# A change to a kernel

A Trainium2 kernel in raw Bass. Each change is traced through the code before it is run; then its result is given, and at the end why.

## The inputs

From the reference program:

~~~python
D_MODEL = 1024
BATCH = 1
SEQ = 512
DEPTH = 1
MIX_WIDTH = D_MODEL
SSM_WIDTH = MIX_WIDTH // 2
SSM_GROUP = 16
SSM_GROUPS = SSM_WIDTH // SSM_GROUP
SSM_STATE = 64
ATTN_WIDTH = MIX_WIDTH - SSM_WIDTH
HEAD_DIM = 64
N_Q_HEADS = ATTN_WIDTH // HEAD_DIM
N_KV_HEADS = 2
Q_PER_KV = N_Q_HEADS // N_KV_HEADS
KV_WIDTH = N_KV_HEADS * HEAD_DIM
IN_WIDTH = SSM_WIDTH + ATTN_WIDTH + 2 * KV_WIDTH
WINDOW = 128
BLOCK = 128
ROPE_DIM = HEAD_DIM // 4
ROPE_THETA = 500000.0
D_FF = -(-8 * D_MODEL // (3 * 256)) * 256
NORM_EPS = 1e-6
DT_MIN = 1e-3
DT_MAX = 1e-1
MASK_VALUE = -1e30
DEPTH_2 = 2
N_MIXERS = 2
N_ATTN_LAYERS = (DEPTH_2 + 1) // 2
N_HGRN_LAYERS = DEPTH_2 // 2
ATTN_HEAD_DIM = 64
ATTN_HEADS = D_MODEL // ATTN_HEAD_DIM
DILATED_PATTERNS = ((128, 1), (512, 4), (2048, 16))
N_GROUPS = len(DILATED_PATTERNS)
ROPE_THETA_2 = 10000.0
HGRN_EXPAND = 128
HGRN_HEADS = D_MODEL // HGRN_EXPAND
HGRN_DK = HGRN_EXPAND
HGRN_DV = D_MODEL // HGRN_HEADS
HGRN_CHUNK = 64
def setup_inputs(seed=0):
    out = dict(first_inputs(seed))
    for name, value in second_inputs(seed + 1).items():
        if name != "x":
            out[name + "_2"] = value
    return out
def setup_inputs(seed=0):
    import zlib
    import numpy as np
    out = dict(_drawn_inputs(seed))
    spreads = {}
    factors = {'ssm_lambda_re': 200.0,
     'b_glu': 5.164,
     'attn_sinks': 7.005,
     'hgrn_norm_g_2': 67.866,
     'lb_logits_2': 8.0,
     'ssm_lambda_im': 35.104,
     'ssm_log_dt': 40.856,
     'ssm_b_re': 48.376,
     'ssm_b_im': 48.768,
     'ssm_c_re': 48.768,
     'ssm_c_im': 48.928}
    for name, (base, spread) in spreads.items():
        noise = np.random.default_rng([zlib.crc32(name.encode()), seed]).standard_normal(out[name].shape)
        drawn = base * np.exp(spread * noise) if base else spread * noise
        out[name] = __import__('jax').numpy.asarray(drawn.astype(out[name].dtype))
    for name, factor in factors.items():
        out[name] = (out[name] * factor).astype(out[name].dtype)
    return out
~~~

## The kernel

This version passes the check below. Parts that the changes do not touch are left out, as marked.

~~~python
from contextlib import ExitStack
import numpy as np
import concourse.bass as bass
from concourse import mybir
P = 128
T = 512
D = 1024
DC = D // P
TB = T // P
CLASSES = 4
assert CLASSES == TB
HALF = 512
# ... lines 13 to 43 left out
        self.before = before
# ... lines 45 to 66 left out
STAGES = plan()
# ... lines 68 to 72 left out
def build(nc, w, x_in, gains_in, lam_in, sink_in, bc_in, c_in, pos_in, iota_in, const_in, freq_in, mask_in, rope2_in,
# ... lines 74 to 171 left out
    root = extra("root", [T])
# ... lines 173 to 191 left out
    o_far = at("o_far", where["root"], [2, TB, 66])
# ... lines 193 to 211 left out
    ps = nc.alloc_psum_tensor("ps", [P, 8, T], f32)
    SUM, MEAN, ROW = 7, 6, 6
    O_LAST = 4
    SPREAD_MEAN = 4
# ... lines 216 to 218 left out
    root4, rstd4, mean4, var4 = (by_token[:, n, :] for n in range(4))
# ... lines 220 to 227 left out
    LN = [(f"{kind}_{part}_{layer}", 8) for layer in "ah" for part in ("mix", "ffn") for kind in ("out", "res")]
    YB = counts([("glu", 4), ("w_out", 8), ("res_mix", 8), ("ffn", 8), ("res_ffn", 8)] + LN)
    HB = counts([("0", FFN1_PARTS[0]), ("1", FFN1_PARTS[1])] +
                [(f"{layer}{n}", FFN2_PART) for layer in "ah" for n in range(2)])
    SUMS = [("pre_mix", 8), ("ssm", 4), ("attn", 0), ("post_mix", 1), ("pre_ffn", 8), ("post_ffn", 1)]
    for part in ("mix_a", "ffn_a"):
        SUMS += [("mean_" + part, 0), ("var_" + part, 8)]
    SUMS += [(f"head{n}", 1) for n in range(HG_HEADS)]
    for part in ("mix_h", "ffn_h"):
        SUMS += [("mean_" + part, 0), ("var_" + part, 8)]
    SB = counts(SUMS)
    SK = {name: k for k, (name, _) in enumerate(SUMS)}
    SK_ROOT = counts([(name, 0 if name.startswith("mean") else 1) for name, _ in SUMS])
    ACCS = [("post_mix", "w_out"), ("post_ffn", "ffn"), ("mean_mix_a", "out_mix_a"), ("mean_ffn_a", "out_ffn_a"),
            ("mean_mix_h", "out_mix_h"), ("mean_ffn_h", "out_ffn_h")]
    ACC = {name: k for k, (name, _) in enumerate(ACCS)}
    MEANS = {name: k for k, (name, _) in enumerate(ACCS[2:])}
    PR = {name: k for k, name in enumerate(
        ["lr", "dt", "z", "k", "f", "e", "two_k", "em1", "mag", "th", "r", "r_turn", "r_hi", "r_lo", "sin", "sin_half",
         "c1", "am1", "ai", "den", "nr", "ni", "fr", "fi", "t0", "t1", "mag2", "mag4"])}
    def sem(name):
        return nc.alloc_semaphore(name)
    raw_ready = [sem("raw_ready0"), sem("raw_ready1")]
    whi_ready = sem("whi_ready")
    half_hi, half_lo = sem("half_hi"), sem("half_lo")
    wlo_ready = sem("wlo_ready")
    tile_done = sem("tile_done")
    tile_free = {e: sem("tile_free_" + e) for e in ("dve", "act")}
    xhi_ready = sem("xhi_ready")
    xlo_ready = sem("xlo_ready")
    y_ready = sem("y_ready")
    merge_ready = sem("merge_ready")
    gate_scaled = sem("gate_scaled")
    silu_ready = sem("silu_ready")
    hid_pre = sem("hid_pre")
    hid_half = sem("hid_half")
    hid_ready = sem("hid_ready")
    sq_ready = sem("sq_ready")
    sq_used = sem("sq_used")
    acc_ready = sem("acc_ready")
    acc_summed = sem("acc_summed")
# ... lines 269 to 274 stand in the diff
    rstd_spread = sem("rstd_spread")
    mean4_ready = sem("mean4_ready")
    mean_spread = sem("mean_spread")
    x_ready = [sem("x_ready0"), sem("x_ready1")]
    gains_ready = sem("gains_ready")
    consts_ready = sem("consts_ready")
    small_ready = sem("small_ready")
    row_ready, row_turned = sem("row_ready"), sem("row_turned")
    eps_ready = sem("eps_ready")
    mask_ready = sem("mask_ready")
    turn_ready = sem("turn_ready")
    sines_ready = sem("sines_ready")
    rope_ang = sem("rope_ang")
    rope_ready = sem("rope_ready")
    pads_zero = sem("pads_zero")
    ab_ready, ca_ready = sem("ab_ready"), sem("ca_ready")
    lw_done, lw_ready = sem("lw_done"), sem("lw_ready")
    kt_done, kt_ready, kt_zero = sem("kt_done"), sem("kt_ready"), sem("kt_zero")
    angle_ready, table_ready = sem("angle_ready"), sem("table_ready")
    bu_done = sem("bu_done")
    bu_free = sem("bu_free")
    v_ready = sem("v_ready")
    yssm_done = sem("yssm_done")
    pre_gelu = sem("pre_gelu")
    gate_ready = sem("gate_ready")
    vt1_done, vt1_ready = sem("vt1_done"), sem("vt1_ready")
    kr1_swap, kr1_ready = sem("kr1_swap"), sem("kr1_ready")
    qr1_swap, qr1_ready = sem("qr1_swap"), sem("qr1_ready")
    s1_done = sem("s1_done")
    max1_ready = sem("max1_ready")
    p1_ready = sem("p1_ready")
    p1t_done, p1t_ready = sem("p1t_done"), sem("p1t_ready")
    o1_done, o1_ready = sem("o1_done"), sem("o1_ready")
    o1t_done, o1_scaled = sem("o1t_done"), sem("o1_scaled")
    h_back = sem("h_back")
    vt2_done = sem("vt2_done")
    rot_ready = sem("rot_ready")
# ... lines 312 to 316 left out
    far_ready = sem("far_ready")
    mix_half, mix_exp = sem("mix_half"), sem("mix_exp")
    sums_sent = sem("sums_sent")
    last_far = [sem(f"last_far{hh}") for hh in range(2)]
    joined = sem("joined")
    o2_done, o2_ready = sem("o2_done"), sem("o2_ready")
    o2t_done = sem("o2t_done")
    rope2_ready = sem("rope2_ready")
    hm_ready = sem("hm_ready")
    lb_half, lb_exp = sem("lb_half"), sem("lb_exp")
    dec_ready = sem("dec_ready")
    a_done, a_ready = sem("a_done"), sem("a_ready")
    ht_done, ht_ready = sem("ht_done"), sem("ht_ready")
    kv_done, st_ready = sem("kv_done"), sem("st_ready")
    oh_done, oh_ready = sem("oh_done"), sem("oh_ready")
    out_done = sem("out_done")
    LAST = STAGES["down_h1"]
    SMALL = 9
    PAIRED = ("gate_up0", "up_a0", "up_h0")
    OUT_PAIRED = ("attn_out", "hgrn_out")
    PAIR_ORDER = ((0, 0), (0, 1), (1, 0), (1, 1), (0, 2), (0, 3), (0, 4), (1, 2), (0, 5), (0, 6), (1, 3), (0, 7), (1, 4),
                  (1, 5), (1, 6), (1, 7))
    TRIPLE_ORDER = ((0, 0), (0, 1), (1, 0), (0, 2), (1, 1), (0, 3), (1, 2), (0, 4), (1, 3), (0, 5), (0, 6), (1, 4), (0, 7),
                    (1, 5), (1, 6), (1, 7))
    W_IN_BANKS = (0, 1, 4, 5)
    TURN_FROM = 4
    GLU_BANKS = (0, 1, 2, 1)
    BLOCKS1 = [(b, min(b, 1) + 1) for b in range(TB)]
    STEPS1 = [(i, hh, b, n) for i in range(2) for hh in range(2) for b, n in BLOCKS1]
    Q1_BANKS = (4, 5, 1, 2)
    GLU_PER_STEP = [2] * 8 + [3] * 5 + [1, 0, 0]
    GLU_FROM = np.cumsum([0] + GLU_PER_STEP).tolist()
    GATES1 = {5: 0, 9: 1, 12: 2, 15: 3}
    SPLITS1 = {1: 0, 6: 1, 8: 2, 13: 3}
    SQUARES1 = {7: 0, 10: 1, 14: 2}
    SSM_SUM = 0
# ... lines 353 to 358 stand in the diff
        return (DC - 1, st.kc - 6 if st.body[0] == 1 else st.kc - 2)
    def joins(p, j):
        return j == 3 and not (isinstance(p, int) and p == 1)
    def widest(st):
        return max(st.body) * st.kc * P
    def next_width(st, c):
        own = c < len(st.body) - 1 or st.trips > 1
        after = [s for s in STAGES.values() if s.before is st] if c == len(st.body) - 1 else []
        return max([widest(st)] * own + [widest(s) for s in after])
    def first(i):
        return isinstance(i, int) and i == 0
    def four_banks(st, t):
        return ((st.tile0 % 2, (st.tile0 + 1) % 2, 2, 3))[t % 4]
    def pair_bank(st, p, sub, j):
        return four_banks(st, j) if first(p) else (st.tile0 + 9 * sub + j) % 2
    def bank_of(st, t):
        return four_banks(st, t) if st.name in PAIRED + OUT_PAIRED else (st.tile0 + t) % 2
    def read_before(before, st, t):
        return max((u + 1 for u in range(before.tiles) if bank_of(before, u) == bank_of(st, t)), default=0)
    def run(eng, st, body):
        if st.trips == 1:
            body(0, False)
        elif st is LAST:
            with eng.Fori(0, st.trips - 1) as i:
                body(i, False)
            body(st.trips - 1, True)
        else:
            with eng.Fori(0, st.trips) as i:
                body(i, False)
    with nc.Block() as block:
        @block.sync
        def _(sp):
            def load_x():
                for half in range(2):
                    sp.dma_start(x_raw[:, 4 * half:4 * half + 4, :], x_in[:, 4 * half:4 * half + 4, :]) \
                      .then_inc(x_ready[half], 16)
            for name, st in STAGES.items():
                def load(i, last, st=st, src=w[name]):
                    for c, tiles in enumerate(st.body):
# ... lines 398 to 402 left out
                        part = src[row, :, 0:width] if isinstance(row, int) else \
                            src[ds(row, 1), :, 0:width].rearrange("a p n -> p (a n)")
                        sp.dma_start(raw[:, slot, 0:width], part).then_inc(raw_ready[slot], 16)
# ... lines 406 to 413 left out
                if name == "attn_out":
                    sp.wait_ge(o2_ready, TB * HEAD_PAIRS)
                    sp.wait_ge(joined, HEAD_PAIRS - 1)
                    for b in range(TB):
                        sp.dma_start(o_far[:, 0, b, :], o_class[32 * b:32 * b + 32, 1, 0, :, :]).then_inc(last_far[0], 16)
            for c in range(DC):
                sp.wait_ge(result_ready, c + 1)
                sp.dma_start(out[:, c, :], h[:, c, :]).then_inc(out_done, 16)
            sp.wait_ge(out_done, 16 * DC)
        @block.gpsimd
        def _(pool):
            for pads in (ab_re, ab_neg, ca_re, ca_im):
                last = pool.memset(pads[:, :, :, :], 0.0)
            last.then_inc(pads_zero, 1)
            pool.wait_ge(mask_ready, 1)
            pool.memset(k_tau[:, :, :, :], 0.0).then_inc(kt_zero, 1)
            def accumulate(name, event):
                for c in range(DC - 1):
                    pool.wait_ge(y_ready, YB[event] + c + 1)
                    last = pool.tensor_tensor(acc_sq if c else acc, y[:, c, :], y[:, c, :], ALU.mult)
                    if c:
                        pool.drain()
                        last = pool.tensor_tensor(acc, acc, acc_sq, ALU.add)
                    if c < DC - 2:
                        pool.drain()
                last.then_inc(acc_ready, 1)
            def send(pa, old):
                pool.wait_ge(o2_ready, TB * pa + TB)
                if not (isinstance(pa, int) and pa == 0):
                    pool.wait_ge(joined, pa)
                pool.sem_inc(sums_sent, 1)
                for hh in range(2):
                    for b in range(TB):
                        pool.dma_start(o_far[:, hh, b, :], o_class[32 * b:32 * b + 32, old, hh, :, :]).then_inc(far_ready, 16)
            for name, event in ACCS[:2]:
                accumulate(name, event)
            send(0, 0)
# ... lines 451 to 456 stand in the diff
                slot, per = (st.slab0 + c) % 2, st.cum[-1]
                pe.wait_ge(wlo_ready, st.slab0 + c + 1 + len(st.body) * i)
                hi, lo = xs or (x_hi, x_lo)
                for m in range(st.body[c]):
                    t = st.cum[c] + m
                    if st.name in PAIRED:
                        pe.wait_ge(tile_free[st.reader], st.free0 + t - 3 + per * i)
                    elif first(i) and t < 2:
                        bank_read(st, t)
                    elif st.free0 + t >= 2:
                        pe.wait_ge(tile_free[st.reader], st.free0 + t - 1 + per * i)
                    o = ps[:, bank_of(st, t), :]
                    for k in range(st.kc):
                        a = (m * st.kc + k) * P
                        pe.matmul(o, w_lo[:, slot, a:a + P], hi[:, k, :], start=k == 0, stop=False)
                        pe.matmul(o, w_hi[:, slot, a:a + P], lo[:, k, :], start=False, stop=False)
                        last = pe.matmul(o, w_hi[:, slot, a:a + P], hi[:, k, :], start=False, stop=k == st.kc - 1)
                    last.then_inc(tile_done, 1)
            def bank_read(st, t):
                before = st.before
                if before is None:
                    return
                pe.wait_ge(tile_free[before.reader], before.free0 + read_before(before, st, t))
            def read_out(before, st):
                if before.reader != st.reader:
                    pe.wait_ge(tile_free[before.reader], before.free0 + before.tiles)
            def first_slab(st, xs, ready, before, beside=None, chunks=None):
                slot, chunks = st.slab0 % 2, chunks or range(st.kc)
                if 0 in chunks:
                    pe.wait_ge(wlo_ready, st.slab0 + 1)
                hi, lo = xs or (x_hi, x_lo)
                for k in chunks:
                    first, last_one = k == 0, k == st.kc - 1
                    pe.wait_ge(ready, before + k + 1)
                    for m in range(st.body[0]):
                        if first:
                            bank_read(st, m)
# ... lines 494 to 577 left out
            def spread(bank, column):
                for b in range(TB):
                    last = pe.transpose(ps[:, bank, b * P:(b + 1) * P], column[:, b:b + 1].to_broadcast([P, P]), ident)
                return last
            def spread_rstd(name):
                pe.wait_ge(rstd_ready, SK_ROOT[name] + 1)
                spread(SPREAD[name], rstd4).then_inc(rstd_spread, 1)
# ... lines 585 to 589 left out
            def turn_row(nth):
                pe.wait_ge(row_ready, nth)
                for b in range(TB):
                    last = pe.matmul(ps[:, ROW, b:b + 1], root[0:1, b * P:(b + 1) * P], one[0:1, :], start=b == 0, stop=True,
# ... lines 594 to 602 left out
            def turn_input(part):
                j, n = divmod(part, 2)
                if part == 0:
# ... lines 606 to 622 left out
            def w_in_slab(c):
                slot = (st.slab0 + c) % 2
                pe.wait_ge(wlo_ready, st.slab0 + c + 1)
                for m in range(2):
# ... lines 627 to 630 left out
                    for k in range(st.kc):
                        a, nth = (m * st.kc + k) * P, m * st.kc + k
                        if c == 1 and nth == 3:
                            spread_rstd("pre_mix")
                        if c == 4 and TURN_FROM <= nth < TURN_FROM + 2 * STEP:
                            turn_input(nth - TURN_FROM)
# ... lines 637 to 902 left out
            def dense_normed(name, part, layer, xs=None, hid=None, operand=None, begun=0):
                st, mean, var = STAGES[name], f"mean_{part}_{layer}", f"var_{part}_{layer}"
                out, nth = YB[f"out_{part}_{layer}"], MEANS[mean]
                paired = name in OUT_PAIRED
                if not paired and (operand or hid is not None):
                    first_slab(st, xs, hid_ready if hid is not None else xlo_ready,
                               hid if hid is not None else XB[operand], None, range(begun, st.kc))
                hi, lo = xs or (x_hi, x_lo)
                shift_point = (4, 2) if paired else shift_at(st)
                for t in range(4 if paired else st.body[0], DC):
                    c, m = divmod(t, st.body[0])
                    slot = (st.slab0 + c) % 2
                    if paired and t == 4:
                        pe.wait_ge(half_lo, OUT_PAIRED.index(name) + 1)
                    elif m == 0 or paired and t == 5:
                        pe.wait_ge(wlo_ready, st.slab0 + c + 1)
                    if t < 2:
                        bank_read(st, t)
                    else:
                        pe.wait_ge(tile_free[st.reader], st.free0 + t - (3 if paired else 1))
                    o = ps[:, bank_of(st, t), :]
                    for k in range(st.kc):
                        if (t, k) == shift_point:
                            pe.wait_ge(root_ready, SK[mean])
                            pe.wait_ge(y_ready, out + 1)
                            pe.matmul(ps[:, SUM, :], ones, y[:, 0, :], start=True, stop=True).then_inc(acc_summed, 1)
                        if (t, k) == fold_at(st):
                            pe.wait_ge(root_ready, SK[mean] + 1)
                            pe.wait_ge(folded, nth + 1)
                            token_sum(MEAN, acc, True, False)
                            token_sum(SUM, acc_sq, True, False)
                        a = (m * st.kc + k) * P
                        pe.matmul(o, w_lo[:, slot, a:a + P], hi[:, k, :], start=k == 0, stop=False, skip_group_check=True)
                        pe.matmul(o, w_hi[:, slot, a:a + P], lo[:, k, :], start=False, stop=False, skip_group_check=True)
                        last = pe.matmul(o, w_hi[:, slot, a:a + P], hi[:, k, :], start=False, stop=k == st.kc - 1,
                                         skip_group_check=True)
                    last.then_inc(tile_done, 1)
                pe.wait_ge(y_ready, out + DC)
                token_sum(MEAN, y[:, DC - 1, :], False, True).then_inc(mean_ready, 1)
                j = SB[var] + DC - 1
                pe.wait_ge(sq_ready, j + 1)
                token_sum(SUM, sq[:, j % 2, :], False, True).then_inc(sq_used, 1)
                pe.wait_ge(mean4_ready, nth + 1)
                spread(SPREAD_MEAN, mean4).then_inc(mean_spread, 1)
                spread_rstd(var)
            def norm_and_ffn(layer, proj, up, down):
                dense_normed(proj, "mix", layer, operand=proj, begun=DC - 1, xs=(xo_hi, xo_lo) if layer == "h" else None)
                dense(f"{up}0", up)
                dense(f"{down}0", None, (hid_hi, hid_lo), HB[f"{layer}0"])
                dense(f"{up}1")
                dense_normed(f"{down}1", "ffn", layer, xs=(hid_hi, hid_lo), hid=HB[f"{layer}1"])
            norm_and_ffn("a", "attn_out", "up_a", "down_a")
            st = STAGES["hgrn_in"]
            O_BANK = SUM
            def hgrn_tile(hd, par, j, chunks):
                c, m = 2 * par + j // 2, j % 2
                slot, o = (st.slab0 + c) % 2, ps[:, (st.tile0 + 3 * par + j) % 2, :]
                if 0 in chunks:
                    if m == 0:
                        pe.wait_ge(wlo_ready, st.slab0 + 2 * hd + j // 2 + 1)
                    pe.wait_ge(tile_free["act"], st.free0 + 3 * hd + j - 1)
                for k in chunks:
                    a = (m * DC + k) * P
                    pe.matmul(o, w_lo[:, slot, a:a + P], x_hi[:, k, :], start=k == 0, stop=False)
                    pe.matmul(o, w_hi[:, slot, a:a + P], x_lo[:, k, :], start=False, stop=False)
                    last = pe.matmul(o, w_hi[:, slot, a:a + P], x_hi[:, k, :], start=False, stop=k == DC - 1)
                if DC - 1 in chunks:
                    last.then_inc(tile_done, 1)
            def step(hd, par, project, attend):
                a, old = hd - 1, 1 - par
                o_bank = O_BANK if project else O_LAST
                if project:
                    hgrn_tile(hd, par, 0, range(DC))
                else:
                    out_part(0, range(0, 4))
                if attend:
                    pe.wait_ge(dec_ready, a + 1)
                    if first(a):
                        pe.wait_ge(tile_free["act"], st.free0 + 3)
                    for b in range(TB):
                        sl = slice(b * P, (b + 1) * P)
                        last = pe.matmul(ps[:, 2, sl], k_dec[:, old, sl], q_dec[:, old, sl], start=True, stop=True)
                    last.then_inc(a_done, 1)
                    pe.wait_ge(tile_free["act"], st.free0 + 3 * a + 3)
                    for n, src in enumerate((k_dec, hg_v)):
# ... lines 988 to 1071 left out
        def _(act):
# ... lines 1073 to 1081 left out
            def split_hi(st, c, i, unready=False):
# ... lines 1083 to 1088 left out
                act.activation(w_hi[:, slot, 0:width], raw[:, slot, 0:width], ACT.Copy).then_inc(whi_ready, 1)
            def part_hi(event, c, src, scale=1.0):
                act.activation(chunk(x_hi, c), src, ACT.Copy, scale=scale).then_inc(xhi_ready, 1)
# ... lines 1092 to 1104 left out
            act.activation(w_hi[:, 0, :], raw[:, 0, :], ACT.Copy).then_inc(whi_ready, 1)
# ... lines 1106 to 1127 left out
            act.activation(masks[:, :], mask_raw[:, :], ACT.Copy)
            act.activation(ident_b[:, :], ident, ACT.Copy).then_inc(mask_ready, 1)
# ... lines 1130 to 1134 left out
            for j in range(STEP):
                for n, sign in enumerate((1.0, -1.0)):
                    act.wait_ge(lw_done, 2 * j + n + 1)
                    act.activation(lw[:, n, STEP - 1 - j, :, :].rearrange("p a c -> p (a c)"), ps[:, 2 + n, :],
                                   ACT.Copy, scale=sign).then_inc(lw_ready, 1)
            act.wait_ge(kt_zero, 1)
            act.wait_ge(kt_done, 1)
            for q in range(4):
                rows = slice(GW * q, GW * q + GW)
                last = act.activation(k_tau[rows, :, :, rows],
                                      ps[rows, 6, :].rearrange("p (i j c) -> p i j c", i=4, j=STEP), ACT.Copy)
            last.then_inc(kt_ready, 1)
            act.wait_ge(vt1_done, 1)
            act.activation(v1_tok[:, :, :].rearrange("p a c -> p (a c)"), ps[:, 0, :], ACT.Copy).then_inc(vt1_ready, 1)
# ... lines 1149 to 1156 left out
            def gate(c, i):
# ... lines 1158 to 1163 left out
                act.activation(tmp[:, c, :], tmp[:, c, :], ACT.Copy, bias=0.5, scale=0.5).then_inc(gate_ready, 1)
# ... lines 1165 to 1167 left out
            act.activation(half_glu, gains[:, GAIN_AT["b_glu"] + 4:GAIN_AT["b_glu"] + 8], ACT.Copy, scale=0.5)
# ... lines 1169 to 1185 left out
            def row_square(b):
                act.wait_ge(o1_ready, 13 + b)
                act.drain()
                act.activation(sq[:, 1, :], o1_tok[:, b, :], ACT.Square, accum_out=mean4[:, b:b + 1])
# ... lines 1190 to 1200 left out
            act.activation(root4, mean4, ACT.Sqrt, bias=eps[:, 0:1], scale=1.0 / HALF).then_inc(root_ready, 1)
# ... lines 1202 to 1235 left out
            act.activation(root[0:1, :], ps[0:1, SUM, :], ACT.Copy).then_inc(row_ready, 1)
# ... lines 1237 to 1239 left out
            for n in range(2):
                def gated(st, c, i, n=n):
# ... lines 1242 to 1247 left out
                    act.activation(chunk(hid_hi, k), tmp[:, 3, :], ACT.Copy).then_inc(hid_half, 1)
# ... lines 1249 to 1260 left out
            def attention(p, sub, i, project, attend):
                old, pa = 1 - sub, p - 1
                for j in range(10):
                    if first(p) and j == 0:
                        split_hi(st, 1, 0)
                    if project and j <= 8 and j % 2 == 0 and not (first(p) and j <= 2):
# ... lines 1267 to 1270 left out
                        act.activation(w_hi[:, n0 % 2, :], raw[:, n0 % 2, :], ACT.Copy).then_inc(whi_ready, 1)
# ... lines 1272 to 1293 left out
                    if project and j <= 8:
# ... lines 1295 to 1298 left out
                        last = act.activation(tile, bank, ACT.Copy)
                        if j % 3 != 2:
# ... lines 1301 to 1304 left out
                            for a in range(4):
                                to, at_ = 32 * a, 32 * (a ^ 1)
                                last = act.activation(turned[to:to + 32], bank[at_:at_ + 32], ACT.Copy)
# ... lines 1308 to 1314 left out
            def value_out(p, sub, t):
                act.wait_ge(vt2_done, 3 * p + t // 3 + 1)
                act.activation(v_tok[:, sub, t // 3, :, :].rearrange("p a c -> p (a c)"), ps[:, 7, :],
                               ACT.Copy).then_inc(vtok_ready, 1)
            def mix_weights(nth):
                act.wait_ge(mix_half, nth)
# ... lines 1321 to 1338 left out
                        act.wait_ge(hid_ready, HB[key] + k - 1)
                        act.activation(tmp[:, t % 2, :], ps[:, bank_of(st, t), :], ACT.Relu).then_inc(tile_free["act"], 1)
                        act.drain()
                        act.activation(chunk(hid_hi, k), tmp[:, t % 2, :], ACT.Square).then_inc(hid_half, 1)
                return body
            def flat_trips(st, body):
                paired = st.name in OUT_PAIRED
                if paired:
                    slot = st.slab0 % 2
                    act.wait_ge(raw_ready[slot], 16 * (st.slab0 // 2 + 2))
                    act.wait_ge(tile_done, st.tile0 + st.cum[1])
                    for half, done in enumerate((half_hi, whi_ready)):
                        cols = slice(SLAB // 2 * half, SLAB // 2 * half + SLAB // 2)
                        act.activation(w_hi[:, slot, cols], raw[:, slot, cols], ACT.Copy).then_inc(done, 1)
                    split_hi(st, 0, 1)
                for i in range(st.trips):
                    for c in range(len(st.body)):
                        begun = paired and (i, c) != (1, 1)
                        if not (st is LAST and i == st.trips - 1 and c == len(st.body) - 1) and not begun:
                            split_hi(st, c, i)
                        body(c, i)
            def normed_out(name, layer, part):
                st, var, out = STAGES[name], f"var_{part}_{layer}", YB[f"out_{part}_{layer}"]
                nth = MEANS[f"mean_{part}_{layer}"]
                shift, _ = shift_at(st)
                def body(c, i):
                    for m in range(st.body[c]):
                        t = st.cum[c] + m + st.cum[-1] * i
                        if t == shift:
                            act.wait_ge(acc_summed, nth + 1)
                            act.activation(root[:, :], ps[:, SUM, :], ACT.Copy, scale=1.0 / P).then_inc(root_ready, 1)
                        if t >= shift:
                            for d in range(shift + 1) if t == shift else (t,):
                                act.wait_ge(y_ready, out + max(d, shift) + 1)
                                square(var, d, y[:, d, :])
                flat_trips(st, body)
# ... lines 1375 to 1380 stand in the diff
                    if c > 1 or not after:
                        last = act.activation(h[:, c, :], y[:, c, :], ACT.Identity, scale=g, bias=b)
                    if after:
# ... lines 1384 to 1389 stand in the diff
                normed(layer, "mix", n, up)
                rest(f"{up}0", hidden(f"{layer}0"))
                rest(f"{down}0")
                rest(f"{up}1", hidden(f"{layer}1"))
                normed_out(f"{down}1", layer, "ffn")
                if after:
                    split_next(0, 0, 0, 0)
                normed(layer, "ffn", n, after)
            def split_next(hd, par, i, n):
                st = STAGES["hgrn_in"]
                c = 2 * par + n + 1
                slot, width = (st.slab0 + c) % 2, SLAB // 2 if n == 0 else SLAB
                act.wait_ge(raw_ready[slot], 16 * ((st.slab0 + c) // 2 + 1 + 2 * i))
                act.wait_ge(tile_done, st.tile0 + 3 * hd + 2 * n)
                act.activation(w_hi[:, slot, 0:width], raw[:, slot, 0:width], ACT.Copy).then_inc(whi_ready, 1)
            act.wait_ge(rot_ready, 6 * HEAD_PAIRS)
            for n, dst in enumerate((a_mask, run_mask, start_mask)):
                act.dma_start(dst[:, :], hmask_in[:, n]).then_inc(hm_ready, 16)
            act.wait_ge(lb_half, 1)
            act.activation(lbp[:, 2:4, :].rearrange("p a c -> p (a c)"), lbp[:, 2:4, :].rearrange("p a c -> p (a c)"),
                           ACT.Exp).then_inc(lb_exp, 1)
            norm_and_ffn("a", "attn_out", "up_a", "down_a", 0, "hgrn_in")
            st = STAGES["hgrn_in"]
            def step(hd, par, i, project, attend):
                a = hd - 1
                banks = [ps[:, four_banks(st, j) if first(hd) else (st.tile0 + 3 * par + j) % 2, :] for j in range(3)]
                if project:
                    split_next(hd, par, i, 1 if first(hd) else 0)
                    act.wait_ge(tile_done, st.tile0 + 3 * hd + 1)
                    if not (isinstance(hd, int) and hd < 2):
                        act.wait_ge(dec_ready, hd - 1)
                    act.activation(hg_q[:, par, :], banks[0], ACT.Silu).then_inc(tile_free["act"], 1)
                if attend:
                    act.wait_ge(ht_done, a + 1)
                    act.activation(k_tok[:, :, :].rearrange("p a c -> p (a c)"), ps[:, 3, :], ACT.Copy)
                    act.activation(v_htok[:, :, :].rearrange("p a c -> p (a c)"), ps[:, 4, :], ACT.Copy) \
# ... lines 1426 to 1437 left out
                if project:
                    act.wait_ge(tile_done, st.tile0 + 3 * hd + 3)
                    act.activation(hg_v[:, par, :], banks[2], ACT.Copy).then_inc(tile_free["act"], 1)
                if attend:
                    act.wait_ge(sq_used, SB["head0"] + a + 1)
                    act.wait_ge(rstd_ready, SK_ROOT["head0"] + a)
                    act.activation(root[:, :], ps[:, 5, :], ACT.Sqrt, bias=eps[:, 0:1], scale=1.0 / P) \
                       .then_inc(root_ready, 1)
            def head_hi(hd):
                act.wait_ge(oh_ready, hd + 1)
                act.activation(chunk(xo_hi, hd), chunk(hg_o, hd), ACT.Copy).then_inc(xhi_ready, 1)
# ... lines 1449 to 1459 left out
        def _(dve):
            tt, ts, stt, settle = dve.tensor_tensor, dve.tensor_scalar, dve.scalar_tensor_tensor, dve.drain
            def split_lo(st, c, i):
# ... lines 1463 to 1466 left out
                tt(w_lo[:, slot, 0:width], raw[:, slot, 0:width], w_hi[:, slot, 0:width].bitcast(f32), ALU.subtract) \
                    .then_inc(wlo_ready, 1)
            def second_lo(name, half):
# ... lines 1470 to 1473 left out
                last = tt(w_lo[:, slot, cols], raw[:, slot, cols], w_hi[:, slot, cols].bitcast(f32), ALU.subtract)
                if half == 1 or name == "hgrn_in":
                    last.then_inc(wlo_ready, 1)
            def next_lo(st, half):
                slot, cols = st.slab0 % 2, slice(SLAB // 2 * half, SLAB // 2 * half + SLAB // 2)
                dve.wait_ge(whi_ready, st.slab0 + 5)
                last = tt(w_lo[:, slot, cols], raw[:, slot, cols], w_hi[:, slot, cols].bitcast(f32), ALU.subtract)
                if half:
                    last.then_inc(wlo_ready, 1)
            def part_lo(event, c, src):
                dve.wait_ge(xhi_ready, XB[event] + c + 1)
                tt(chunk(x_lo, c), src, chunk(x_hi, c).bitcast(f32), ALU.subtract).then_inc(xlo_ready, 1)
            def part_lo_gain(event, c, src, scale):
                dve.wait_ge(xhi_ready, XB[event] + c + 1)
                stt(x_lo[:, c, :], src, scale, x_hi[:, c, :].bitcast(f32), ALU.mult, ALU.subtract).then_inc(xlo_ready, 1)
# ... lines 1489 to 1500 left out
            tt(w_lo[:, 0, :], raw[:, 0, :], w_hi[:, 0, :].bitcast(f32), ALU.subtract).then_inc(wlo_ready, 1)
# ... lines 1502 to 1508 left out
            def exp_parts(z):
# ... lines 1510 to 1513 left out
                ts(col("k"), col("k"), ROUND, None, ALU.subtract)
# ... lines 1515 to 1545 left out
            ts(col("k"), col("k"), ROUND, None, ALU.subtract)
# ... lines 1547 to 1556 left out
            ts(col("r_hi"), col("t1"), ROUND, 1 / 65536.0, ALU.subtract, ALU.mult)
# ... lines 1558 to 1566 left out
            ts(tmp[:, 0, :], tmp[:, 0, :], ROUND, None, ALU.subtract)
# ... lines 1568 to 1570 left out
            def input_powers():
# ... lines 1572 to 1590 left out
                tt(col("ni"), col("ni"), col("t0"), ALU.subtract)
# ... lines 1592 to 1606 left out
                tt(power[:, 0, 2, :], col("t0"), col("t1"), ALU.subtract)
# ... lines 1608 to 1613 left out
            def product(out_re, out_im, many, one_re, one_im, n):
# ... lines 1615 to 1621 left out
                tt(out_re, parts[0], parts[1], ALU.subtract)
# ... lines 1623 to 1628 left out
            def input_matrix():
# ... lines 1630 to 1634 left out
                for g in range(2):
                    rows, cols = slice(64 * g, 64 * g + 64), slice(16 * g, 16 * g + 16)
                    tt(ab_re[rows, :, :, cols], ab_part[rows, 0], ab_part[rows, 1], ALU.subtract)
                    last = stt(ab_neg[rows, :, :, cols], ab_part[rows, 2], -1.0, ab_part[rows, 3], ALU.mult, ALU.subtract)
                settle()
                dve.sem_inc(ab_ready, 1)
            def output_matrix():
# ... lines 1642 to 1647 left out
                for g in range(2):
                    rows, cols = slice(64 * g, 64 * g + 64), slice(16 * g, 16 * g + 16)
                    tt(ca_re[rows, :, :, cols], ca_part[0][rows], ca_part[1][rows], ALU.subtract)
# ... lines 1651 to 1668 left out
            def angles_end():
                stt(turns, turns, ROUND, ang, ALU.subtract, ALU.subtract)
                settle()
                tt(ang, low, turns, ALU.subtract)
# ... lines 1673 to 1715 left out
            def modulate(bt):
# ... lines 1717 to 1729 left out
                tt(out_im, out_im, more_im, ALU.subtract)
# ... lines 1731 to 1736 left out
            def demodulate(bt):
# ... lines 1738 to 1746 left out
                tt(out_re, out_re, more_re, ALU.subtract)
                stt(out_im, out_im, -1.0, more_im, ALU.mult, ALU.subtract)
# ... lines 1749 to 1781 left out
            def maximum1(s):
# ... lines 1783 to 1792 left out
                tt(st_[:, 6:8], sinks, st_[:, 2:4], ALU.subtract).then_inc(max1_ready, 1)
# ... lines 1794 to 1884 left out
            def post_norm(name, g, after):
                scale = invert(name)
                for c in range(DC):
# ... lines 1888 to 1890 left out
                    if c:
                        after(c - 1)
                settle()
                after(DC - 1)
# ... lines 1895 to 1907 left out
            for n in range(2):
                def gated(st, c, i, n=n):
# ... lines 1910 to 1923 left out
                    tt(chunk(hid_lo, k), tmp[:, 3, :], chunk(hid_hi, k).bitcast(f32), ALU.subtract).then_inc(hid_ready, 1)
# ... lines 1925 to 1928 left out
            def join(pair, sub):
# ... lines 1930 to 1941 left out
                tt(mix[:, 1, :], mix[:, 0, :], flat(near_max[:, sub]), ALU.subtract)
                tt(mixed, lows, far_max, ALU.subtract).then_inc(mix_half, 1)
# ... lines 1944 to 1963 left out
            def attention(p, sub, i, project, attend):
                old, pa = 1 - sub, p - 1
                for j in range(10):
# ... lines 1967 to 2000 left out
                    if project and j <= 8 and j % 2 == 0 and not (first(p) and j <= 2):
# ... lines 2002 to 2004 left out
                        tt(w_lo[:, n0 % 2, :], raw[:, n0 % 2, :], w_hi[:, n0 % 2, :].bitcast(f32), ALU.subtract) \
# ... lines 2006 to 2027 left out
            def hidden(key):
                def body(st, c, i):
                    for m in range(2):
# ... lines 2031 to 2035 left out
                        tt(chunk(hid_lo, k), tmp[:, 2 + t % 2, :], chunk(hid_hi, k).bitcast(f32), ALU.subtract) \
                            .then_inc(hid_ready, 1)
                return body
            def normed_out(name, layer, part):
                st, var, nth = STAGES[name], f"var_{part}_{layer}", MEANS[f"mean_{part}_{layer}"]
                shift, _ = shift_at(st)
                paired = st.name in OUT_PAIRED
                def third_lo(half):
# ... lines 2044 to 2048 left out
                    tt(w_lo[:, slot, cols], raw[:, slot, cols], w_hi[:, slot, cols].bitcast(f32), ALU.subtract) \
                        .then_inc((half_lo, wlo_ready)[half], 1)
                def shifted(c):
                    if part == "mix":
                        stt(y[:, c, :], h[:, c, :], ALPHA, root[:, :], ALU.mult, ALU.subtract)
                    else:
                        tt(y[:, c, :], y[:, c, :], root[:, :], ALU.subtract)
# ... lines 2056 to 2062 left out
                def body(c, i):
                    for m in range(st.body[c]):
# ... lines 2065 to 2067 left out
                        if t < shift and part == "mix":
# ... lines 2069 to 2075 left out
                        if t == shift - 1:
                            dve.wait_ge(root_ready, SK[f"mean_{part}_{layer}"] + 1)
                            for d in range(shift):
                                tt(y[:, d, :], y[:, d, :], root[:, :], ALU.subtract)
                        if shift - 1 <= t < DC - 1:
                            shifted(t + 1)
                            settle()
                        if t == shift:
                            for d in range(1, shift):
                                fold(d)
                        if shift <= t < DC - 1:
                            fold(t)
                        if t == DC - 2:
                            dve.sem_inc(folded, 1)
                for i in range(st.trips):
                    for c in range(len(st.body)):
                        if paired:
                            split = (0, 1) if (i, c) == (0, 1) else None
                        else:
                            split = None if st is LAST and i == st.trips - 1 and c == len(st.body) - 1 else (c, i)
                        if split:
                            split_lo(st, *split)
                        body(c, i)
                if paired:
                    next_lo(st, 0)
            def layer_norm(layer, part, n, after):
                name, var, nth = f"mean_{part}_{layer}", f"var_{part}_{layer}", MEANS[f"mean_{part}_{layer}"]
                mean, scale = ps[:, SPREAD_MEAN, :], ps[:, SPREAD[var], :]
                dve.wait_ge(mean_ready, nth + 1)
                ts(mean4, ps[:, MEAN, 0:TB], 1.0 / D, None, ALU.mult).then_inc(mean4_ready, 1)
                settle()
                tt(var4, mean4, mean4, ALU.mult)
                settle()
                dve.wait_ge(sq_used, SB[var] + DC)
                stt(var4, ps[:, SUM, 0:TB], 1.0 / D, var4, ALU.mult, ALU.subtract).then_inc(var4_ready, 1)
                if part == "mix":
                    next_lo(STAGES[{"a": "attn_out", "h": "hgrn_out"}[layer]], 1)
                dve.wait_ge(root_ready, SK[var] + 1)
                dve.reciprocal(rstd4, root4).then_inc(rstd_ready, 1)
                dve.wait_ge(mean_spread, nth + 1)
                for c in range(2):
                    tt(y[:, c, :], y[:, c, :], mean, ALU.subtract)
# ... lines 2118 to 2125 stand in the diff
                        ts(h[:, c, :], y[:, c, :], gain(f"ln_{part}_g{n}", c), gain(f"ln_{part}_b{n}", c), ALU.mult, ALU.add)
                        settle()
                        part_lo(after, c, h[:, c, :])
                        if c:
                            for half in range(1 if after == "hgrn_in" else 2):
                                second_lo("hgrn_in" if after == "hgrn_in" else after + "0", half)
                    elif after and c > 2:
                        part_lo(after, c - 1, h[:, c - 1, :])
                    if c + 2 < DC:
                        settle()
                if after:
                    part_lo(after, DC - 1, h[:, DC - 1, :])
            def norm_and_ffn(layer, proj, up, down, n, after):
                normed_out(proj, layer, "mix")
                layer_norm(layer, "mix", n, up)
                rest(f"{up}0", hidden(f"{layer}0"))
                rest(f"{down}0", tiles(residual))
                rest(f"{up}1", hidden(f"{layer}1"))
                normed_out(f"{down}1", layer, "ffn")
                layer_norm(layer, "ffn", n, after)
            a0, b0 = GAIN_AT["lb0"], GAIN_AT["lb1"]
            l0, l1 = gains[:, a0:a0 + HG_HEADS], gains[:, b0:b0 + HG_HEADS]
            tt(lbp[:, 4, :], l0, l1, ALU.max)
            settle()
            tt(lbp[:, 2, :], l0, lbp[:, 4, :], ALU.subtract)
            tt(lbp[:, 3, :], l1, lbp[:, 4, :], ALU.subtract).then_inc(lb_half, 1)
            dve.wait_ge(lb_exp, 1)
            tt(lbp[:, 4, :], lbp[:, 2, :], lbp[:, 3, :], ALU.add)
            settle()
            dve.reciprocal(lbp[:, 5, :], lbp[:, 4, :])
            settle()
            tt(lbp[:, 0, :], lbp[:, 3, :], lbp[:, 5, :], ALU.mult)
            tt(lbp[:, 1, :], lbp[:, 2, :], lbp[:, 5, :], ALU.mult)
            settle()
            norm_and_ffn("a", "attn_out", "up_a", "down_a", 0, "hgrn_in")
            dve.wait_ge(hm_ready, 48)
            st = STAGES["hgrn_in"]
            def split_next(hd, par, n):
                slot, width = (st.slab0 + 2 * par + n + 1) % 2, SLAB // 2 if n == 0 else SLAB
                dve.wait_ge(whi_ready, st.slab0 + 2 * hd + n + 2)
                tt(w_lo[:, slot, 0:width], raw[:, slot, 0:width], w_hi[:, slot, 0:width].bitcast(f32), ALU.subtract) \
                    .then_inc(wlo_ready, 1)
            def head_lo(hd):
                dve.wait_ge(xhi_ready, XB["hgrn_out"] + hd + 1)
                tt(chunk(xo_lo, hd), chunk(hg_o, hd), chunk(xo_hi, hd).bitcast(f32), ALU.subtract).then_inc(xlo_ready, 1)
            def finish(a, bank):
                dve.wait_ge(root_ready, SK["head0"] + a + 1)
                dve.reciprocal(rstd[:, :], root[:, :]).then_inc(rstd_ready, 1)
# ... lines 2174 to 2269 left out
def layout(a):
# ... lines 2271 to 2295 left out
    for layer, name in enumerate(("a", "h")):
        for n in range(2):
            w[f"up_{name}{n}"] = slabs(a["ffn_w_up_2"][layer], 8, np.arange(16 * n, 16 * n + 16), 2)
            w[f"down_{name}{n}"] = slabs(a["ffn_w_down_2"][layer][2048 * n:2048 * n + 2048], 16, np.arange(8), 1)
# ... lines 2300 to 2304 left out
    for layer in range(2):
        vectors += [a["ln_mix_g_2"][layer], a["ln_mix_b_2"][layer], a["ln_ffn_g_2"][layer], a["ln_ffn_b_2"][layer]]
# ... lines 2307 to 2339 left out
~~~

## The check

Each version is built for the chip and then run in the instruction-level simulator with its race detector on. The run must end, and the outputs must be finite and agree with the reference within bounds. A version can fail by a data race, a semaphore race, a deadlock, NaN or inf, wrong values, a read of memory that it has not written, or a refusal by the build. The simulator fills memory that was never written with NaN and refuses most reads of bytes that still belong to an earlier tile. The race detector takes semaphore waits and drains, with what follows from them, as order. Queue order serves between TensorE's matmuls and transposes, except in the row-tile case below; on another engine it does not order a compute instruction's write after an earlier compute instruction's read, whatever the distance. It also counts as data races, when nothing orders them, two engines on one PSUM bank and 32-partition quadrant, reads included; two matmuls from different row tiles of one tiling mode into one bank and quadrant; and two Pool instructions in which different Q7 cores both read or both write the same 16 partitions, the cores being counted from each operand's start partition. A wait on an engine's compute instruction covers its earlier compute instructions. Most reads of SBUF or PSUM bytes last written under another tensor's name are refused, padding included.

## Change 1, to the kernel above

~~~diff
--- before.py
+++ after.py
@@ -269,6 +269,7 @@
     folded = sem("folded")
     var4_ready = sem("var4_ready")
     mean_ready = sem("mean_ready")
+    mean_kept, centred = sem("mean_kept"), sem("centred")
     root_ready = sem("root_ready")
     result_ready = sem("result_ready")
     rstd_ready = sem("rstd_ready")
@@ -353,6 +354,8 @@
     LO_SPLITS1 = {1: 0, 6: 1, 8: 2, 13: 3}
     GLUS1 = {8: 1, 11: 2, 14: 3}
     NEAR2 = [min(b, 1) + 1 for b in range(TB)]
+    ON_POOL = [(4, 5, 6, 7)] * 3 + [(5, 6, 7)]
+    CENTRED = [0, 4, 8, 12]
     def shift_at(st):
         return (1, 4) if st.body[0] == 1 else (2, 2)
     def fold_at(st):
@@ -451,6 +454,10 @@
             with pool.Fori(0, HEAD_PAIRS // 2 - 1) as i:
                 send(2 * i + 1, 1)
                 send(2 * i + 2, 0)
+            for nth in range(len(MEANS)):
+                pool.wait_ge(mean_kept, nth + 1)
+                for c in ON_POOL[nth]:
+                    pool.tensor_tensor(y[:, c, :], y[:, c, :], root[:, :], ALU.subtract).then_inc(centred, 1)
         @block.tensor
         def _(pe):
             def slab(st, c, i, xs=None):
@@ -1375,6 +1382,12 @@
                 act.wait_ge(var4_ready, nth + 1)
                 act.activation(root4, var4, ACT.Sqrt, bias=eps[:, 1:2], scale=1.0).then_inc(root_ready, 1)
             def normed(layer, part, n, after):
+                nth = MEANS[f"mean_{part}_{layer}"]
+                def keep_mean():
+                    act.wait_ge(mean_spread, nth + 1)
+                    act.activation(root[:, :], ps[:, SPREAD_MEAN, :], ACT.Copy).then_inc(mean_kept, 1)
+                if not after:
+                    keep_mean()
                 for c in range(DC):
                     act.wait_ge(y_ready, YB[f"res_{part}_{layer}"] + c + 1)
                     g, b = gain(f"ln_{part}_g{n}", c), gain(f"ln_{part}_b{n}", c)
@@ -1384,6 +1397,8 @@
                         act.activation(x_hi[:, c, :], y[:, c, :], ACT.Identity, scale=g, bias=b).then_inc(xhi_ready, 1)
                     else:
                         last.then_inc(result_ready, 1)
+                    if after and c == 0:
+                        keep_mean()
             def norm_and_ffn(layer, proj, up, down, n, after):
                 normed_out(proj, layer, "mix")
                 split_hi(STAGES[f"{up}0"], 0, 0)
@@ -2118,8 +2133,10 @@
                 settle()
                 dve.wait_ge(rstd_spread, NTH_SPREAD[var] + 1)
                 for c in range(DC):
+                    if c in ON_POOL[nth]:
+                        dve.wait_ge(centred, CENTRED[nth] + c + 1 - ON_POOL[nth][0])
                     tt(y[:, c, :], y[:, c, :], scale, ALU.mult).then_inc(y_ready, 1)
-                    if c + 2 < DC:
+                    if c + 2 < DC and c + 2 not in ON_POOL[nth]:
                         tt(y[:, c + 2, :], y[:, c + 2, :], mean, ALU.subtract)
                     if after and c < 2:
                         settle()
~~~

### Trace

1. The hunks, in order.
 - Semaphores `mean_kept` and `centred` are added.
 - Constants `ON_POOL` (channels 4-7 three times, then 5-7) and `CENTRED = [0, 4, 8, 12]` are added.
 - Pool gets a tail loop over the four means. It reads `root` and rewrites some `y[:, c, :]`.
 - ACT `normed` gets `keep_mean`, a Copy of PSUM bank `SPREAD_MEAN` (4) into `root`. It is issued before the channel loop when `after` is empty, and otherwise after channel 0.
 - DVE `layer_norm` waits on `centred` for the Pool channels and skips their subtraction.

2. Names and indices. `MEANS` numbers `mean_mix_a`, `mean_ffn_a`, `mean_mix_h`, `mean_ffn_h` as 0 to 3. In `ON_POOL`, nth 0-2 take four channels and nth 3 takes three. The running totals before each are 0, 4, 8, 12, which equals `CENTRED`. For nth 0 and c=4 the DVE wait is 0+4+1-4 = 1, and for c=7 it is 4. For nth 3, c=5 gives 12+5+1-5 = 13 and c=7 gives 15. The Pool increments 4+4+4+3 = 15 times, so the counts agree.

3. Is every channel centred exactly once? Channels 0 and 1 are subtracted by `for c in range(2)`. In the loop c=0 subtracts 2 and c=1 subtracts 3. At c=2, channel 4 is in `ON_POOL[0]` and is skipped, and 5, 6, 7 are skipped likewise. For nth 3, c=2 has c+2=4, not in (5, 6, 7), so DVE does channel 4 and the Pool does 5-7. No channel is missed or doubled.

4. Can the chain deadlock? For nth 0, DVE at c=4 waits for `centred` 1. That needs `mean_kept` 1, which ACT gives after its c=0 work. That work needs `y_ready` of c=0, issued by DVE long before, and `mean_spread` 1, which PE gives before its `spread_rstd(var)`. DVE's `part_lo` for c=0 and c=1 waits only on `xhi_ready`. At c=0 ACT raises it before `keep_mean`, and at c=1 after, with nothing that depends on `centred`. For nth 3, `keep_mean` needs only `mean_spread`. The Pool tail follows its `send` work, whose waits are on attention events before the first norm. The printed lines show no cycle.

5. Operand legality on the Pool. `y` and `root` are used by engines and DMA-free ALU code as SBUF tensors, `root` being an `extra` of [.., T]. The earlier Pool `accumulate` already takes `y[:, c, :]`, so no Pool operand is in PSUM. Each core works on its own 16 partitions in both inputs and the output, since all start at partition 0. The two sides therefore do not cross cores.

6. Does rewriting `root` collide with its old readers? DVE reads `root` in `shifted(...)`. Those reads precede `mean4_ready` on DVE, PE waits for that before `spread(SPREAD_MEAN, mean4)`, and ACT waits for `mean_spread`. So `keep_mean` follows them. The next ACT write of `root` comes in the next `normed_out` or head step. DVE has by then waited for the final `centred` value, and ACT's later work waits on y or hidden events issued after that. The Pool reads are closed as well.

7. Does the Pool write of `y[:, 4..7, :]` collide with earlier readers? ACT's squares of y come earlier on ACT than the instruction that raises `mean_kept`, so that wait covers them. PE's `token_sum(MEAN, y[:, DC - 1, :], ...)` precedes its `spread` on the same queue, and `mean_spread` covers it. DVE's shifts precede `mean4_ready`. No fault is found in SBUF.

8. Now bank 4. Who reads it while ACT copies it? DVE has `mean = ps[:, SPREAD_MEAN, :]` and reads it in every remaining mean subtraction. The Trainium skill's PSUM page says that two different engines on one bank and quadrant at once raise `PSUM_COLLISION`, ScalarE read against VectorE read included. The check counts the same.

9. Trace nth 0 (`mix_a`, `after` = `up_a`).
 - DVE: `wait_ge(mean_spread, 1)`, subtract 0, subtract 1 (both read bank 4), settle, `wait_ge(rstd_spread, ...)`. Then at c=0, `tt(y[:, 0, :], ..., scale, ALU.mult).then_inc(y_ready, 1)`, followed by `tt(y[:, 2, :], y[:, 2, :], mean, ALU.subtract)`, which reads bank 4 over all 128 partitions.
 - ACT: `wait_ge(y_ready, YB["res_mix_a"] + 1)`, the x_hi activation of channel 0 with `xhi_ready`, then `keep_mean`: `wait_ge(mean_spread, 1)`, already true, and the Copy reads bank 4 over all 128 partitions.

10. Does anything order subtraction 2 against that Copy? The `y_ready` increment sits on the multiply before the subtraction, so ACT's wait covers subtractions 0 and 1 but not 2. In the other direction, DVE would have to wait for `mean_kept`, or for `centred`, before subtraction 2. Its first `centred` wait is at c=4. The `xhi_ready` wait in `part_lo` at c=0 follows subtraction 2, and ACT raises it before the Copy. Neither direction is ordered.

11. Subtraction 3 at c=1 is the same. DVE has waited for `xhi_ready` of channel 0, which comes before the Copy on ACT. ACT's next wait, on `y_ready` c=1, is after the Copy. In time, the Copy follows one ACT activation of 512 elements, while DVE performs subtraction 2, a `ts`, `part_lo` and the c=1 work, so an overlap is plausible as well as unordered.

12. Trace nth 3 (`ffn_h`, no `after`). `keep_mean` waits only for `mean_spread` 4. DVE waits for the same value and then reads bank 4 for channels 0 and 1. Both are released by the same PE transpose and read the bank together. This is the plainest form of the same fault, met later.

13. Could an omitted line supply the order? The ACT loop and the DVE loop are both printed whole across the diff and the kernel text between its hunks. No wait stands between these accesses. The omitted lines lie outside the text of the two loops, and `second_lo`, whose body is partly left out, is called only after subtractions 2 and 3.

14. Weighing. The counts, coverage, SBUF order and progress all hold, and the arithmetic would be right if the reads did not collide. The fault expected first is the unordered ACT and DVE reads of bank 4: in the first layer norm, `keep_mean` against DVE's subtractions of channels 2 and 3. It recurs in each later norm and at the last one comes straight from a shared release. The forecast is a data race reported as a PSUM bank conflict.

Verdict before the run: it fails with a data race (chance of passing: 4 in 100).

### Result

The version failed with a data race.

~~~text
PsumBankConflict: PSUM bank conflict (core 0): Activation READ(ps) and the earlier DVE READ(ps) both use PSUM bank 4, partitions 0-31, and nothing orders them: the earlier instruction is DVE instruction #1394 and engine Activation is only synchronized with DVE instructions through #1393.
Prior Instruction I-11967 : DVE TensorTensor out=[dt.float32@y_55_set+1024:[[4096, 128], [1, 512]]] in=[dt.float32@y_55_set+1024:[[4096, 128], [1, 512]], dt.float32@ps_set+2048:[[4096, 128], [1, 512]]] op=AluOpType.subtract 
Current Instruction I-9225 : ACT Activation wait:S[mean_spread]>=1 out=[dt.float32@root_121_set:[[512, 128], [1, 512]]] in=[dt.float32@ps_set+2048:[[4096, 128], [1, 512]], 0, 1, 0] func=ActivationFunctionType.Copy  update:S[mean_kept]++1
~~~

## Trying a fix

Steps 9 and 10 found this fault: I-11967 is DVE's subtraction of channel 2, I-9225 is `keep_mean`, both on bank 4. A repair must order the Copy after subtractions 0 and 1 and before 2, including step 12's last norm; one placement and one `mean_kept` wait do so.

~~~diff
--- before.py
+++ after.py
@@ -1387,6 +1387,4 @@
                     act.wait_ge(mean_spread, nth + 1)
                     act.activation(root[:, :], ps[:, SPREAD_MEAN, :], ACT.Copy).then_inc(mean_kept, 1)
-                if not after:
-                    keep_mean()
                 for c in range(DC):
                     act.wait_ge(y_ready, YB[f"res_{part}_{layer}"] + c + 1)
@@ -1398,5 +1396,5 @@
                     else:
                         last.then_inc(result_ready, 1)
-                    if after and c == 0:
+                    if c == 0:
                         keep_mean()
             def norm_and_ffn(layer, proj, up, down, n, after):
@@ -2137,4 +2135,6 @@
                         dve.wait_ge(centred, CENTRED[nth] + c + 1 - ON_POOL[nth][0])
                     tt(y[:, c, :], y[:, c, :], scale, ALU.mult).then_inc(y_ready, 1)
+                    if c == 0:
+                        dve.wait_ge(mean_kept, nth + 1)
                     if c + 2 < DC and c + 2 not in ON_POOL[nth]:
                         tt(y[:, c + 2, :], y[:, c + 2, :], mean, ALU.subtract)
~~~

In all four norms the `y_ready` wait for channel 0 puts the Copy after subtractions 0 and 1, and `mean_kept` puts subtraction 2 and the later ones after the Copy. The new wait closes no cycle, because the multiply that ACT needs is issued before it. `mean_kept` still rises once per norm. The remaining risk is a second fault among the Pool's accesses to `y` and `root`, where some neighbouring lines are not printed. Chance of passing: 86 in 100.

The patched version passed the check.

The pass confirms the order added around the Copy, and that no second fault shows in the simulator; the patched version was not run on a chip. It cures the fault: all centring by the Pool stays. It gives up the overlap of the Copy with DVE's work after channel 0, and in the last norm the Copy starts after channel 0's output. No hunk was tested alone. The place of the Copy is one choice, not a need as "must" suggests: a Copy ordered before all of DVE's subtractions, or after the last of them, would keep the two engines' reads of bank 4 apart as well (not run).

## Why change 1 failed

The check counts two engines on one PSUM bank and quadrant as a race, reads included, and step 8 cites the Trainium skill's PSUM page for the same rule. Before the change the printed lines of ACT's `normed` did not read the bank, so DVE needed no wait against ACT there. On trn2 an overlap raises `PSUM_COLLISION` and the readers mostly get wrong data, so a chip could give wrong results if the two reads overlap in time (not run).

The trace in hindsight. The forecast was right, and steps 9 and 10 decided it. Step 11's channel 3 and step 12's last norm are sound by the code, but the message names only the pair with channel 2 in the first norm, so neither was shown by a run. The patched version orders both. The pass also settles, for the simulator, the counts and coverage of steps 2 and 3, and for the patched version the SBUF order of steps 6 and 7. Step 4's progress is settled only for the patched version, where the last norm's Copy also needs `y_ready` and DVE waits for `mean_kept`. Step 5 inferred the memory of `y` from `accumulate`, its declaration being left out.

To carry over. When a change gives an engine a new access to a PSUM bank and quadrant, find the waits that order it against every access of the other engines to that bank and quadrant, including those issued after the instruction that carries the increment; two reads conflict too.
